# A change to a kernel

A Trainium2 kernel in raw Bass. Each change is traced through the code before it is run; then its result is given, and at the end why.

## The inputs

From the reference program:

~~~python
D_MODEL = 1024
BATCH = 1
SEQ = 256
DEPTH = 2
CTX_LEN = 256
GRID_W = 64
HALF_W = D_MODEL // 2
OUT_W = 2 * HALF_W
NA_HEADS = 8
NA_HD = HALF_W // NA_HEADS
NA_WIN_ROWS = 8
NA_WIN_COLS = 16
DN_HEADS = 4
DN_DK = HALF_W // DN_HEADS
DN_DV = DN_DK
WA_HEADS = 8
WA_KV_HEADS = 2
WA_GROUP = WA_HEADS // WA_KV_HEADS
WA_HD = HALF_W // WA_HEADS
WINDOW = 128
SSD_HEADS = 8
SSD_HD = HALF_W // SSD_HEADS
SSD_INNER = SSD_HEADS * SSD_HD
SSD_GROUPS = 2
SSD_STATE = 128
CHUNK = 64
CONV_K = 5
ROPE_BASE = 10000.0
EPS = 1e-6
NEG_INF = -1e30
FF_DENSE = 2816
N_EXPERTS = 8
TOP_K = 2
FF_EXPERT = 3584
N_EVEN = (DEPTH + 1) // 2
N_ODD = DEPTH // 2
EV_SIZES = (NA_HEADS * NA_HD, NA_HEADS * NA_HD, NA_HEADS * NA_HD, DN_HEADS * DN_DK, DN_HEADS * DN_DK, DN_HEADS * DN_DV, DN_HEADS * DN_DV, 4 * DN_HEADS)
EV_IN = sum(EV_SIZES)
OD_IN = sum(OD_SIZES)
kernel_name = 'hybrid_natten_deltanet_swa_ssd_moe_dit'
F32 = jnp.float32
~~~

The reference program's inputs, by name, type and shape:

~~~text
x: float32 [1, 256, 1024]
c: float32 [1, 1024]
ctx: float32 [1, 256, 1024]
c_ctx: float32 [1024]
ada_w: float32 [2, 1024, 6144]
ada_b: float32 [2, 6144]
norm_w: float32 [2, 4, 1024]
ev_w_in: float32 [1, 1024, 3600]
ev_w_out: float32 [1, 1024, 1024]
na_rpb: float32 [1, 8, 15, 31]
dn_conv: float32 [1, 5, 1536]
dn_a_log: float32 [1, 2, 4]
dn_dt_bias: float32 [1, 2, 4]
dn_norm: float32 [1, 128]
ffn_w1: float32 [1, 1024, 2816]
ffn_w3: float32 [1, 1024, 2816]
ffn_w2: float32 [1, 2816, 1024]
od_w_in: float32 [1, 1024, 2320]
od_w_out: float32 [1, 1024, 1024]
wa_sink: float32 [1, 8]
ssd_conv: float32 [1, 5, 1024]
ssd_a_log: float32 [1, 2, 8]
ssd_dt_bias: float32 [1, 2, 8]
ssd_d: float32 [1, 8]
ssd_norm: float32 [1, 512]
moe_router: float32 [1, 1024, 8]
moe_w1: float32 [1, 8, 1024, 3584]
moe_w3: float32 [1, 8, 1024, 3584]
moe_w2: float32 [1, 8, 3584, 1024]
~~~

## The kernel

This version passes the check below. Parts that the changes do not touch are left out, as marked.

~~~python
from contextlib import ExitStack
import concourse.bass as bass
from concourse import mybir
F32 = mybir.dt.float32
F32R = mybir.dt.float32r
U32 = mybir.dt.uint32
ALU = mybir.AluOpType
ACT = mybir.ActivationFunctionType
AX = mybir.AxisListType
P = 128
D = 1024
KD = D // P
# ... lines 13 to 30 left out
def build(nc, t, out):
    with ExitStack() as ctx:
# ... lines 33 to 104 left out
        GROUPS = [(l, g) for l in range(2) for g in range(3)]
        n_deferred = (len(GROUPS) - 1) * KD
        MODS = {0: ((0, 0), (1, 1)), 1: ((1, 2),), 2: ((0, 3),)}
        GATES = {1: (0, 1, 0), 2: (1, 3, 1)}
        stage, abias, anorm = sb("ada_stage", [P, 512]), sb("ada_bias_rows", [P, 512]), sb("ada_norm_rows", [P, 512])
        scP = small[:, 384:640].rearrange("p (k m) -> p k m", k=KD)
        rows = hT[:, 0:2, 0:P]
        adaw = [t["ada_w"][l].rearrange("(k p) n -> p k n", p=P) for l in range(2)]
        s_x, s_const, s_rows, s_misc = sem("x_in"), sem("const_in"), sem("rows_in"), sem("small_in")
        s_first, s_ring = [sem(f"ada_first{k}") for k in range(KD)], [sem(f"ada_ring{i}") for i in range(3)]
        s_tr, s_trc, s_zero, s_sc, s_mh = (sem(x) for x in ("rows_transposed", "cols_copied", "ada_zeroed", "silu_c", "minus_half_set"))
        s_ab, s_au, s_ast, s_at, s_am, s_mg = (sem(f"ada_{x}") for x in
            ("bias_in", "slot_used", "staged", "turned", "cols_made", "gates_made"))
        s_g_out, s_g_in = sem("gate_stored"), sem("gate_spread")
        gate_dram = nc.dram_tensor("gate_rows_dram", (2, 2, 2, D), F32, kind="Internal").ap()
        def ada_bias_landed(n):
            return sum(16 * (4 + 2 * (g in GATES)) for _, g in GROUPS[:n + 1])
        def ada_gates_made(n):
            return sum(g in GATES for _, g in GROUPS[:n + 1])
        def ada_load_bias(sp, n):
            l, g = GROUPS[n]
            for j in range(4):
                a = g * ONE + j * 512
                sp.dma_start(abias[32 * j:32 * j + 2, :], t["ada_b"][l:l + 1, a:a + 512].to_broadcast([2, 512])).then_inc(s_ab, 16)
            if g in GATES:
                half, i, _ = GATES[g]
                for jj in range(2):
                    j = 2 * half + jj
                    sp.dma_start(anorm[32 * j:32 * j + 2, :], t["norm_w"][l, i:i + 1, jj * 512:jj * 512 + 512].to_broadcast([2, 512])).then_inc(s_ab, 16)
        def ada_load_slot(sp, m):
            n, k = divmod(m, KD)
            l, g = GROUPS[n + 1]
            if m >= 3:
                sp.wait_ge(s_au, KD + m - 2)
            sp.dma_start(RING[m % 3], adaw[l][:, k, g * ONE:g * ONE + ONE]).then_inc(s_ring[m % 3], 16)
        def ada_store_gates(sp, n):
            l, g = GROUPS[n]
            if g in GATES:
                half, _, which = GATES[g]
                sp.wait_ge(s_mg, ada_gates_made(n))
                for jj in range(2):
                    j = 2 * half + jj
                    sp.dma_start(gate_dram[l, which, :, jj * 512:jj * 512 + 512], stage[32 * j:32 * j + 2, :]).then_inc(s_g_out, 16)
        def ada_product(pe, slot, k):
            for j in range(4):
                mm = pe.matmul(bank[7][32 * j:32 * j + 32, :], scP[:, k, :], slot[:, 512 * j:512 * j + 512], start=(k == 0), stop=(k == KD - 1))
            mm.then_inc(s_au, 1)
        def ada_slot(pe, m):
            n, k = divmod(m, KD)
            if k == 0:
                pe.wait_ge(s_am, n + 1)
            pe.wait_ge(s_ring[m % 3], 16 * (m // 3) + 16)
            ada_product(pe, RING[m % 3], k)
        def ada_turn(pe, n):
            pe.wait_ge(s_ast, n + 1)
            for b in range(4):
                mm = pe.transpose(bank[7][:, b * P:b * P + P], stage[:, b * P:b * P + P], ident)
            mm.then_inc(s_at, 1)
        def ada_stage_rows(dve, n):
            dve.wait_ge(s_au, KD * (n + 1))
            dve.wait_ge(s_ab, ada_bias_landed(n))
            if n and ada_gates_made(n - 1):
                dve.wait_ge(s_g_out, 32 * ada_gates_made(n - 1))
            dve.tensor_tensor(stage[:, :], bank[7][:, :], abias[:, :], ALU.add).then_inc(s_ast, 1)
        def ada_cols(dve, n):
            l, g = GROUPS[n]
            dve.wait_ge(s_at, n + 1)
            turned = bank[7][:, :].rearrange("p (m j c) -> p j m c", m=4, j=4)
            for half, j in MODS[g]:
                of = turned[:, 2 * half:2 * half + 2, :, :]
                if j % 2 == 0:
                    ins = dve.tensor_copy(modc[:, l, j, :, :].rearrange("p (a m) v -> p a m v", a=2), of[:, :, :, 0:2])
                else:
                    w = cols[:, 0, (l * 4 + j - 1) * 8:(l * 4 + j) * 8].rearrange("p (a m) -> p a m", a=2)
                    for v in range(2):
                        ins = dve.scalar_tensor_tensor(modc[:, l, j, :, v].rearrange("p (a m) -> p a m", a=2), of[:, :, :, v], 1.0, w, ALU.add, ALU.mult)
            ins.then_inc(s_am, 1)
            if g in GATES:
                dve.tensor_tensor(stage[:, :], stage[:, :], anorm[:, :], ALU.mult).then_inc(s_mg, 1)
        def ada_close_group(sp, n):
            ada_store_gates(sp, n)
# ... lines 186 to 209 stand in the diff
                    ada_close_group(sp, n + 1)
            ada_store_gates(sp, len(GROUPS) - 1)
        s_wi0 = [sem(f"in_w{i}") for i in range(3)]
        WIN = t["ev_w_in"].rearrange("(k p) n -> p k n", p=P)
        NWR, WCH = 3, 14
        ORDER = (6, 7, 8, 9, 10, 11, 2, 3, 4, 5, 0, 1, 12, 13)
        WR = [cut(a, KD, 256) for a in (20576, 24672, 8192)]
        WRH = [cut(a + 2048, KD, 256) for a in (20576, 24672, 8192)]
        wg = sb_split("gate_weights", KD * 16, [P, KD, 16])
        s_wg = sem("gate_w")
        def load_in(sp, p):
            c = ORDER[p]
            sp.dma_start(WR[p % NWR], WIN[:, :, c * 256:c * 256 + 256]).then_inc(s_wi0[p % NWR], 16)
        xn0 = G[:, 0:4, :]
        sq0 = catT[:, :, :].rearrange("p (t a) b -> p t (a b)", t=4)
        s_sqa, s_sqv, s_r, s_xa, s_xv, s_tp, s_va, s_vd, s_hh = (sem(f"l0_mix_{x}") for x in
            ("squares_act", "squares_dve", "rms", "xn_act", "xn_dve", "turned", "modulated_act", "modulated_dve", "high"))
        ss0, r0 = small[:, 0:4], small[:, 4:8]
        shift0, scale0 = modc[:, 0, 0, :, :], modc[:, 0, 1, :, :]
        with nc.Block() as block:
            @block.sync
            def _(sp):
                sp.dma_start(rows[44:52, 1, :], t["c"].rearrange("a (k p) -> (a k) p", p=P)).then_inc(s_rows, 16)
                sp.dma_start(rows[52:60, 1, :], t["c_ctx"].rearrange("a (k p) -> (a k) p", p=P)).then_inc(s_rows, 16)
                sp.dma_start(rows[0:64, 0, :], t["norm_w"].rearrange("l i (k p) -> (l i k) p", p=P)).then_inc(s_rows, 16)
                sp.dma_start(rows[64:124, 0, :], t["dn_conv"].rearrange("t (c p) -> (t c) p", p=P)).then_inc(s_rows, 16)
                sp.dma_start(rows[124:125, 0, :], t["dn_norm"]).then_inc(s_rows, 16)
                sp.dma_start(rows[0:40, 1, :], t["ssd_conv"].rearrange("t (c p) -> (t c) p", p=P)).then_inc(s_rows, 16)
                sp.dma_start(rows[40:44, 1, :], t["ssd_norm"].rearrange("a (c p) -> (a c) p", p=P)).then_inc(s_rows, 16)
                sp.dma_start(C[:, :], t["const"]).then_inc(s_const, 16)
                sp.dma_start(X[:, 0:2, :], t["x"].rearrange("(t p) d -> p t d", p=P)).then_inc(s_x, 16)
                sp.dma_start(X[:, 2:4, :], t["ctx"].rearrange("(t p) d -> p t d", p=P)).then_inc(s_x, 16)
                for k in range(KD):
                    sp.dma_start(FIRST[k], adaw[0][:, k, 0:ONE]).then_inc(s_first[k], 16)
                    if k == 3:
                        sp.wait_ge(s_zero, 1)
                        ada_load_bias(sp, 0)
                for p in range(NWR):
                    if p == 2:
                        sp.wait_ge(s_au, KD)
                    load_in(sp, p)
                sp.dma_start(wg[:, :, :], WIN[:, :, 3584:3600]).then_inc(s_wg, 16)
                sp.dma_start(gbias[0:8, 0:1], t["dn_dt_bias"]).then_inc(s_misc, 16)
                sp.dma_start(gbias[0:8, 1:2], t["dn_a_log"]).then_inc(s_misc, 16)
                sp.dma_start(gbias[:, 2:3], t["ssd_dt_bias"]).then_inc(s_misc, 16)
                sp.dma_start(gbias[:, 3:4], t["ssd_a_log"]).then_inc(s_misc, 16)
                sp.dma_start(rowcol[:, 0:8], t["wa_sink"].to_broadcast([P, 8])).then_inc(s_misc, 16)
                sp.dma_start(rowcol[:, 8:16], t["ssd_d"].to_broadcast([P, 8])).then_inc(s_misc, 16)
                sp.wait_ge(s_misc, 96)
            @block.gpsimd
            def _(pool):
                link = linker(pool, "pool")
                pool.memset(scP, 0.0).then_inc(s_sc, 1)
                pool.memset(abias[:, :], 0.0)
                pool.memset(anorm[:, :], 1.0).then_inc(s_zero, 1)
                pool.wait_ge(s_sqa, 3)
                pool.wait_ge(s_sqv, 1)
                pool.wait_ge(s_mh, 1)
                link(pool.tensor_scalar(r0, ss0, 1.0 / D, EPS, ALU.mult, ALU.add))
                pool.tensor_tensor(r0, r0, mhalf[:, 0:4], ALU.pow).then_inc(s_r, 1)
            @block.tensor
            def _(pe):
                pe.wait_ge(s_const, 16)
                pe.wait_ge(s_rows, 112)
                pe.transpose(bank[6][:, 0:125], rows[0:125, 0, :], ident[0:125, 0:125])
                pe.transpose(bank[6][:, 128:188], rows[0:60, 1, :], ident[0:60, 0:60]).then_inc(s_tr, 1)
                def turn(k):
                    for i in range(4):
                        if k == 0:
                            pe.wait_ge(s_xa, i // 2 + 1) if i % 2 == 0 else pe.wait_ge(s_xv, 1 + (i + 1) // 2)
                        mm = pe.transpose(bank[k][:, i * P:(i + 1) * P], xn0[:, i, k * P:(k + 1) * P], ident)
                    mm.then_inc(s_tp, 1)
                pe.wait_ge(s_trc, 1)
                for k in range(KD - 1):
                    turn(k)
                pe.wait_ge(s_sc, 2)
                for k in range(KD):
                    pe.wait_ge(s_first[k], 16)
                    ada_product(pe, FIRST[k], k)
                ada_turn(pe, 0)
                pe.wait_ge(s_am, 1)
                turn(KD - 1)
            @block.vector
            def _(dve):
# ... lines 294 to 306 left out
                ada_stage_rows(dve, 0)
                ada_cols(dve, 0)
                dve.wait_ge(s_am, 1)
# ... lines 310 to 319 left out
            def _(act):
# ... lines 321 to 329 left out
                act.wait_ge(s_am, 1)
# ... lines 331 to 399 left out
                @block.vector
                def _(dve):
                    link = linker(dve, "dve")
                    def maximum(j):
                        lo = 0 if jobs[j][0] < 2 else 256
                        dve.wait_ge(s_s, j + 1)
                        if sink_of:
                            link(dve.tensor_reduce(nm[:, j % 3:j % 3 + 1], bank[j % 3][:, lo:512], AX.X, ALU.max))
                            dve.tensor_scalar(nm[:, j % 3:j % 3 + 1], nm[:, j % 3:j % 3 + 1], sink_of(*jobs[j][1:]), -1.0,
                                              ALU.max, ALU.mult).then_inc(s_m, 1)
                        else:
                            dve.tensor_reduce(nm[:, j % 3:j % 3 + 1], bank[j % 3][:, lo:512], AX.X, ALU.max, negate=True).then_inc(s_m, 1)
                    def normalise(j):
                        lo = 0 if jobs[j][0] < 2 else 256
                        m = j % 3
                        dve.wait_ge(s_e, j + 1)
                        if sink_of:
                            link(dve.tensor_tensor(rs[:, m:m + 1], rs[:, m:m + 1], sk[:, m:m + 1], ALU.add))
                        link(dve.reciprocal(ri[:, m:m + 1], rs[:, m:m + 1]))
                        dve.tensor_scalar(prob[:, m, lo:512], prob[:, m, lo:512], ri[:, m:m + 1], None, ALU.mult).then_inc(s_n, 1)
                    def copy_o(j):
                        tile, c, _ = jobs[2 * j]
                        dve.wait_ge(s_o, 2 * j + 2)
                        dve.tensor_copy(catT[:, c, tile * P:tile * P + P], bank[5 + j % 2][:, 0:P]).then_inc(s_oc, 1)
                    for j in range(n_jobs + 5):
                        if j < n_jobs:
                            maximum(j)
                        if 1 <= j <= n_jobs:
                            normalise(j - 1)
                        if j < n_jobs:
                            dve_beside(dve, j)
                        if j >= 5 and j % 2 == 1:
                            copy_o((j - 5) // 2)
                    if dve_after:
                        dve_after(dve)
                @block.scalar
                def _(act):
                    def expo(j):
                        m = j % 3
                        lo = 0 if jobs[j][0] < 2 else 256
                        act.wait_ge(s_m, j + 1)
                        if j >= 3:
                            act.wait_ge(s_t, j - 2)
                        if sink_of:
                            act.activation(sk[:, m:m + 1], sink_of(*jobs[j][1:]), ACT.Exp, bias=nm[:, m:m + 1])
                        act.activation(prob[:, m, lo:512], bank[m][:, lo:512], ACT.Exp, bias=nm[:, m:m + 1],
                                       accum_out=rs[:, m:m + 1]).then_inc(s_e, 1)
                    def copy_t(j):
                        lo = 0 if jobs[j][0] < 2 else 256
                        act.wait_ge(s_t, j + 1)
                        if j >= 2:
                            act.wait_ge(s_o, j - 1)
                        act.activation(probT[:, j % 2, lo:512], bank[3 + j % 2][:, lo:512], ACT.Copy).then_inc(s_tc, 1)
                    for j in range(n_jobs + 2):
                        if j < n_jobs:
                            expo(j)
                            act_beside(act, j)
                        if j >= 2:
                            copy_t(j - 2)
                    act_after(act)
        nqT, nkT, V, zT = cut(0, 4, NTOK), cut(2048, 4, NTOK), cut(4096, T, 512), cut(6144, 4, NTOK)
        CX = cut(14336, 12, 2, 260)
        FX = cut(14336, 12, 520)[:, :, 0:NTOK]
        conv_tmp, sq = cut(12288, 2, NTOK), cut(13312, 2, NTOK)
        RL = small[:, 64:96]
        natb = cut(23136, 2, 8, 256)
        graw = catT[0:16, 4:8, :]
        wgh = small[:, 256:384].rearrange("p (k n) -> p k n", k=KD)
        s_wi = s_wi0
        s_pj, s_pe_a, s_pe_v, s_bias_in, s_ih, s_il = (sem(x) for x in
            ("in_product", "in_copied_act", "in_copied_dve", "nat_bias_in", "in_w_high", "in_w_low"))
        s_pad = sem("conv_pads")
        in_jobs = [(p, m) for p in range(WCH) for m in range(4 if ORDER[p] in (4, 5) else 2)]
        made = [sum(pp <= p for pp, _ in in_jobs) for p in range(WCH)]
        PAIRS = 6
        s_cd, s_si, s_sq, s_ssp, s_srow, s_stu, s_sse, s_rl = (sem(f"dn_{x}") for x in
            ("convolved", "conv_silu", "squares", "norm_sums", "norm_rows", "norm_rows_turned", "norm_sums_eps", "rnorm"))
        with nc.Block() as block:
            @block.sync
            def _(sp):
# ... lines 480 to 493 stand in the diff
                pool.memset(CX[:, :, :, 0:2], 0.0).then_inc(s_pad, 1)
                pool.memset(CX[:, :, :, 258:260], 0.0).then_inc(s_pad, 1)
                for c in range(8):
                    pool.wait_ge(s_si, c + 1)
                    if c >= 2:
                        pool.wait_ge(s_ssp, c - 1)
                    pool.tensor_tensor(sq[:, c % 2, :], FX[:, c, :], FX[:, c, :], ALU.mult).then_inc(s_sq, 1)
                pool.wait_ge(s_sse, 1)
                link(pool.tensor_tensor(RL, RL, mhalf[:, 0:32], ALU.pow))
                queries = RL.rearrange("p (i c) -> p i c", c=8)[:, :, 0:4]
                pool.tensor_scalar(queries, queries, float(P) ** -0.5, None, ALU.mult).then_inc(s_rl, 1)
            @block.tensor
            def _(pe):
                def sums(q):
                    for c in (2 * q, 2 * q + 1):
                        pe.wait_ge(s_sq, c + 1)
                        pe.matmul(bank[6][0:8, :], cst("eighth")[:, 7 - c:15 - c], sq[:, c % 2, :], start=(c == 0), stop=(c == 7)).then_inc(s_ssp, 1)
                def turn_sums():
                    pe.wait_ge(s_srow, 1)
                    for i in range(T):
                        mm = pe.transpose(bank[6][:, 8 * i:8 * i + 8], sq[0:8, 0, i * P:i * P + P], ident[0:8, 0:8])
                    mm.then_inc(s_stu, 1)
                for j, (p, m) in enumerate(in_jobs):
                    s, c = p % NWR, ORDER[p]
                    if m == 0:
                        if 3 <= p < 7:
# ... lines 520 to 530 stand in the diff
                        st, sp_ = k == 0, k == KD - 1
                        x = slice(m * P, m * P + P)
                        if c in (4, 5):
                            mm = split_matmul(pe, bank[j % 6][:, 0:256], (hT[:, k, x], catT[:, k, x]), (WRH[s][:, k, :], WR[s][:, k, :]), st, sp_)
                        else:
                            mm = split_matmul(pe, bank[j % 6][:, :], (WRH[s][:, k, x], WR[s][:, k, x]), (hT[:, k, :], catT[:, k, :]), st, sp_)
# ... lines 537 to 543 stand in the diff
                        mm = split_matmul(pe, bank[6 + g][0:8, :], (wgh[:, k, x], wg[:, k, x]), (hT[:, k, :], catT[:, k, :]), k == 0, k == KD - 1)
                mm.then_inc(s_pj, 1)
            def evacuate(eng, parity, s_done, p):
                for j, (pp, m) in enumerate(in_jobs):
                    if pp != p or j % 2 != parity:
                        continue
                    eng.wait_ge(s_pj, j + 1)
                    b, scale, c = bank[j % 6][:, :], 1.0, ORDER[p]
                    f = (c % 2) * 2 + m
                    if c < 2:
                        dst, scale = nqT[:, f, :], 0.125
                    elif c < 4:
                        dst = nkT[:, f, :]
                    elif c < 6:
                        dst, b = V[:, m, (c % 2) * 256:(c % 2) * 256 + 256], b[:, 0:256]
                    elif c < 12:
                        dst, b = CX[:, 2 * (c - 6) + m, :, 2:258], b.rearrange("p (s n) -> p s n", s=2)
                    else:
                        dst = zT[:, f, :]
                    if parity == 0:
                        ins = eng.activation(dst, b, ACT.Copy, scale=scale)
                    else:
                        ins = eng.tensor_scalar(dst, b, scale, None, ALU.mult)
                    ins.then_inc(s_done, 1)
            @block.scalar
            def _(act):
                def split(p):
                    if p < WCH:
                        act.wait_ge(s_wi[p % NWR], 16 * (p // NWR) + 16)
                        high(act, WRH[p % NWR], WR[p % NWR]).then_inc(s_ih, 1)
                    elif p == WCH:
                        act.wait_ge(s_wg, 16)
                        high(act, wgh, wg[:, :, :]).then_inc(s_ih, 1)
                def conv_silu(q):
                    act.wait_ge(s_cd, 10 * q + 10)
                    for m in range(2):
                        act.activation(FX[:, 2 * q + m, :], conv_tmp[:, m, :], ACT.Silu).then_inc(s_si, 1)
                split(0)
                split(1)
                for p in range(WCH):
                    evacuate(act, 0, s_pe_a, p)
                    split(p + 2)
                    if 1 <= p <= PAIRS:
                        conv_silu(p - 1)
                    if p == 8:
                        act.wait_ge(s_ssp, 8)
                        act.activation(sq[0:8, 0, :], bank[6][0:8, :], ACT.Copy).then_inc(s_srow, 1)
                act.wait_ge(s_pj, len(in_jobs) + 1)
                act.activation(graw[0:8, 0, :], bank[6][0:8, :], ACT.Copy)
                act.activation(graw[0:8, 1, :], bank[7][0:8, :], ACT.Copy)
            @block.vector
            def _(dve):
                def split(p):
                    if p <= WCH:
                        dve.wait_ge(s_ih, p + 1)
                        v, hi = (WR[p % NWR], WRH[p % NWR]) if p < WCH else (wg[:, :, :], wgh)
                        low(dve, v, hi).then_inc(s_il, 1)
                def convolve_pair(q):
                    halves = lambda v: v.rearrange("p (s n) -> p s n", s=2)
                    dve.wait_ge(s_pad, 2)
                    dve.wait_ge(s_pe_a, q + 1)
                    dve.wait_ge(s_pe_v, q + 1)
                    if q:
                        dve.wait_ge(s_si, 2 * q)
                    for k in range(TAPS):
                        for m in range(2):
                            c, a = 2 * q + m, halves(conv_tmp[:, m, :])
                            if k == 0:
                                dve.tensor_scalar(a, CX[:, c, :, 0:256], DNCONV(0, c), None, ALU.mult).then_inc(s_cd, 1)
                            else:
                                dve.wait_ge(s_cd, 10 * q + 2 * (k - 1) + m + 1)
                                dve.scalar_tensor_tensor(a, CX[:, c, :, k:k + 256], DNCONV(k, c), a, ALU.mult, ALU.add).then_inc(s_cd, 1)
                split(0)
                split(1)
# ... lines 618 to 626 stand in the diff
                    if p == 9:
                        dve.wait_ge(s_stu, 1)
                        dve.tensor_scalar(RL, bank[6][:, 0:32], EPS, None, ALU.add).then_inc(s_sse, 1)
        def convolve(tag, n, n_pool, src, dst, tap_col, tmp):
            s_cp, s_cd, s_si = sem(f"{tag}_convolved_pool"), sem(f"{tag}_convolved_dve"), sem(f"{tag}_conv_silu")
            POOL_STEPS = 2 * TAPS - 1
            def view(v):
                return v.rearrange("p (s n) -> p s n", s=2)
            def on_pool(pool):
                for c in range(n_pool):
                    a = view(dst[:, c, :])
                    pool.tensor_scalar(a, src[:, c, :, 0:256], tap_col(0, c), None, ALU.mult).then_inc(s_cp, 1)
                    for k in range(1, TAPS):
                        m = view(tmp[:, k % 2, :])
                        pool.tensor_scalar(m, src[:, c, :, k:k + 256], tap_col(k, c), None, ALU.mult).then_inc(s_cp, 1)
                        pool.wait_ge(s_cp, POOL_STEPS * c + 2 * k)
                        pool.tensor_tensor(a, a, m, ALU.add).then_inc(s_cp, 1)
            def on_dve(dve, first, last):
                for step in range(first, min(last, (n - n_pool) * TAPS)):
                    c, k = n_pool + step // TAPS, step % TAPS
                    a = view(dst[:, c, :])
                    if k == 0:
                        dve.tensor_scalar(a, src[:, c, :, 0:256], tap_col(0, c), None, ALU.mult).then_inc(s_cd, 1)
                    else:
                        dve.wait_ge(s_cd, step)
                        dve.scalar_tensor_tensor(a, src[:, c, :, k:k + 256], tap_col(k, c), a, ALU.mult, ALU.add).then_inc(s_cd, 1)
            def on_act(act):
                for c in range(n):
                    act.wait_ge(s_cp, POOL_STEPS * (c + 1)) if c < n_pool else act.wait_ge(s_cd, TAPS * (c - n_pool + 1))
                    act.activation(dst[:, c, :], dst[:, c, :], ACT.Silu).then_inc(s_si, 1)
            return on_pool, on_dve, on_act, s_si
        def gate_rows(tag, n, x, bias, alog, out_dt, out_g, sigmoid=None):
            s_1, s_2 = sem(f"{tag}_dve"), sem(f"{tag}_act")
            e, u, lnu, w = (hT[0:n, i, :] for i in range(4))
            a = gbias[0:n, 6:7]
            def on_dve(dve, step):
                if step in (2, 3):
                    return
                k = step if step < 2 else step - 2
                if k > 10:
                    return
                if k:
                    dve.wait_ge(s_1, k)
                if k == 0:
                    ins = dve.tensor_scalar(x, x, bias, None, ALU.add)
                elif k == 1:
                    ins = dve.scalar_tensor_tensor(e, x, -1.0, x, ALU.mult, ALU.min)
                elif k == 2:
                    dve.wait_ge(s_2, 1)
                    ins = dve.tensor_scalar(u, e, 1.0, None, ALU.add)
                elif k == 3:
                    ins = dve.tensor_scalar(w, u, 1.0, None, ALU.subtract)
                elif k == 4:
                    ins = dve.tensor_tensor(e, e, w, ALU.subtract)
                elif k == 5:
                    ins = dve.reciprocal(w, u)
                elif k == 6:
                    ins = dve.tensor_tensor(e, e, w, ALU.mult)
                elif k == 7:
                    dve.wait_ge(s_2, 2)
                    ins = dve.tensor_tensor(e, e, lnu, ALU.add)
                elif k == 8:
                    ins = dve.scalar_tensor_tensor(out_dt, x, 0.0, e, ALU.max, ALU.add)
                elif k == 9:
                    dve.wait_ge(s_2, 3)
                    ins = dve.tensor_scalar(a, a, -1.0, None, ALU.mult)
                else:
                    ins = dve.tensor_scalar(out_g, out_dt, a, None, ALU.mult)
                ins.then_inc(s_1, 1)
            def on_act(act, step):
                if step == 3:
                    act.wait_ge(s_1, 2)
                    act.activation(e, e, ACT.Exp).then_inc(s_2, 1)
                elif step == 6:
                    act.wait_ge(s_1, 3)
                    act.activation(lnu, u, ACT.Ln).then_inc(s_2, 1)
                    act.activation(a, alog, ACT.Exp).then_inc(s_2, 1)
            def finish(act):
                if sigmoid is not None:
                    act.activation(sigmoid, sigmoid, ACT.Sigmoid)
# ... lines 707 to 731 left out
        with nc.Block() as block:
            @block.sync
            def _(sp):
                sp.wait_ge(s_g_out, 32 * ada_gates_made(len(GROUPS) - 1))
                for n, (l, j, v) in enumerate(((0, 0, 0), (0, 1, 0), (1, 0, 0), (1, 1, 0), (0, 0, 1), (0, 1, 1))):
# ... lines 737 to 751 left out
        def columns_and_turns(tag, n_raw, raw, cols_out, n_g, gs, gc, ngc, gl, ekd, exps, after, turned):
# ... lines 753 to 756 left out
            with nc.Block() as block:
                @block.tensor
                def _(pe):
                    for g, r in enumerate(raw):
# ... lines 761 to 763 left out
                    def turn(j):
                        if j >= 4:
                            pe.wait_ge((s_kva, s_kvv)[j % 2], (j - 4) // 2 + 1)
                        for b, src in enumerate(turned[j][0]):
# ... lines 768 to 788 left out
                def _(dve):
                    link = linker(dve, "dve")
                    dve.wait_ge(s_gt, 1)
                    for g, dst in enumerate(cols_out):
# ... lines 793 to 821 left out
        s_bs, s_kb, s_lm, s_pd, s_pa, s_pq, s_dt, s_am, s_qm = (sem(f"dn_{x}") for x in
            ("beta_spread", "beta_keys", "level_masks", "log_decay", "kk", "kq", "decay", "a_masked", "q_masked"))
        with nc.Block() as block:
# ... lines 825 to 828 left out
            def _(pe):
# ... lines 830 to 837 left out
                for g in range(8):
# ... lines 839 to 846 left out
                    if g >= 2:
                        pe.wait_ge(s_am, g - 1)
# ... lines 849 to 868 left out
            def _(dve):
# ... lines 870 to 872 left out
                for g in range(8):
                    dve.wait_ge(s_dt, g + 1)
                    dve.wait_ge(s_pa, g + 1)
                    dve.tensor_tensor(AT[:, g, :], bank[2 + g % 2][:, :], DT[:, g % 2, :], ALU.mult).then_inc(s_am, 1)
# ... lines 877 to 892 left out
        with nc.Block() as block:
# ... lines 894 to 900 left out
            def _(pe):
                def first(l, g):
# ... lines 903 to 905 left out
                    elif g % 2 == 0:
# ... lines 907 to 946 left out
            def _(dve):
# ... lines 948 to 958 left out
                for m in range(8 * (LEVELS - 1)):
# ... lines 960 to 966 left out
                    odd_blocks(l + 1, {1: (1,), 2: (3,), 5: (5,), 7: (7,)}.get(g, ()))
# ... lines 968 to 1120 left out
        def token_tail(tag, l, which, gate_lat, gate_ctx, base, s_y):
# ... lines 1122 to 1132 left out
            def normed(act, i):
                if i >= 2:
                    act.wait_ge(s_tp, KD * (i - 1))
                for half, h in enumerate(halves):
# ... lines 1137 to 1150 left out
            def add(dve, i):
# ... lines 1152 to 1155 left out
                for half, h in enumerate(halves):
                    dve.scalar_tensor_tensor(tmp[:, h], bank[2 * i + half][:, :], rr[:, i:i + 1], gate[:, h], ALU.mult, ALU.mult).then_inc(s_stt, 1)
                for half, h in enumerate(halves):
# ... lines 1159 to 1213 left out
        def load_13(sp, n):
            for m, w in enumerate((w1v, w3v)):
# ... lines 1216 to 1246 left out
        with nc.Block() as block:
# ... lines 1248 to 1288 left out
            def _(pe):
                def out_tile(i):
                    for half, o in enumerate(halves):
# ... lines 1292 to 1326 left out
                for n in range(2, NF):
                    for m, s_h in enumerate((s_h1, s_h3)):
# ... lines 1329 to 1353 left out
                for j, (kind, i, p, at_) in enumerate(od_jobs):
# ... lines 1355 to 1361 left out
                    elif j >= 4:
                        pe.wait_ge((s_dma, s_dmv)[j % 2], j // 2 + 1)
                    b, s = bank[j % 8], p % NOD
                    for tile in range(T if kind == "v" else 1):
                        for k in range(KD):
# ... lines 1367 to 1371 left out
                            elif kind == "v":
                                mm = split_matmul(pe, b[:, tile * P:tile * P + P], x(h, tile * P, P), x(w, at_, P), st, sp_)
                            elif kind == "z":
                                mm = split_matmul(pe, b[:, 0:256], x(h, i * P, P), x(w, 0, 256), st, sp_)
                            elif kind == "dt":
# ... lines 1377 to 1380 left out
            def od_copy(eng, parity, s_done, chunk):
                for j, (kind, i, p, at_) in enumerate(od_jobs):
# ... lines 1383 to 1388 left out
                    elif kind == "k":
                        dst = kT
                    elif kind == "v":
                        dst = V1.rearrange("p t n -> p (t n)")
                    elif kind == "z":
                        dst, b = Z1[:, i, at_ * 256:at_ * 256 + 256], b[:, 0:256]
                    elif kind == "conv":
# ... lines 1396 to 1403 left out
            def _(act):
# ... lines 1405 to 1435 left out
                for n in range(NF):
# ... lines 1437 to 1443 left out
                    elif n == NF - 2:
# ... lines 1445 to 1466 left out
            def _(dve):
# ... lines 1468 to 1481 left out
                for step, (half, k) in enumerate(out_steps):
# ... lines 1483 to 1497 left out
                for n in range(NF):
# ... lines 1499 to 1504 left out
                    elif n == NF - 2:
# ... lines 1506 to 1580 left out
        with nc.Block() as block:
            @block.gpsimd
            def _(pool):
                pool.memset(H, 0.0).then_inc(s_h0, 1)
                pool.wait_ge(s_h0, 1)
                for n, (i, d, tile) in enumerate(ssd_steps):
# ... lines 1587 to 1596 left out
            def _(pe):
                for n, (i, d, tile) in enumerate(ssd_steps):
# ... lines 1599 to 1647 left out
            def _(dve):
# ... lines 1649 to 1651 left out
                for n, (i, d, tile) in enumerate(ssd_steps):
# ... lines 1653 to 1761 left out
        def experts(r):
# ... lines 1763 to 1769 left out
            def load(sp, kind, e, c):
                src = at_expert((w1e, w3e, w2e)[kind], e).rearrange("p a k f -> p (a k) f")
                for h in range(2):
# ... lines 1773 to 1776 left out
                    elif not (isinstance(e, int) and NB * e + c == 0):
# ... lines 1778 to 1815 left out
            if r == 0:
# ... lines 1817 to 1830 left out
                def front_pe(pe):
                    for i in range(2):
                        for half, o in enumerate(halves):
# ... lines 1834 to 1867 left out
                def front_act(act):
# ... lines 1869 to 1880 left out
                    def normed(i):
                        for half, h in enumerate(halves):
# ... lines 1883 to 1902 left out
                def front_dve(dve):
                    link = linker(dve, "dve")
                    for step, (half, k) in enumerate(steps):
# ... lines 1906 to 1910 left out
                    def add(i):
# ... lines 1912 to 1914 left out
                        for half, h in enumerate(halves):
                            dve.scalar_tensor_tensor(tmp1[:, h], bank[2 * i + half][:, :], rr[:, i:i + 1], G[:, 2, h], ALU.mult, ALU.mult).then_inc(s_stt, 1)
                        for half, h in enumerate(halves):
# ... lines 1918 to 2286 left out
~~~

## The check

Each version is built for the chip and then run in the instruction-level simulator with its race detector on. The run must end, and the outputs must be finite and agree with the reference within bounds. A version can fail by a data race, a semaphore race, a deadlock, NaN or inf, wrong values, a read of memory that it has not written, or a refusal by the build. The simulator fills memory that was never written with NaN and refuses most reads of bytes that still belong to an earlier tile.

## Change 1, to the kernel above

~~~diff
--- before.py
+++ after.py
@@ -186,24 +186,26 @@
             if n + 1 < len(GROUPS):
                 sp.wait_ge(s_ast, n + 1)
                 ada_load_bias(sp, n + 1)
-        IN_SLOTS = {p: (2 * i, 2 * i + 1) for i, p in enumerate((1, 2, 3, 4, 7, 8, 9, 10))}
-        IN_STAGE, IN_TURN = {5: 1, 11: 2}, {6: 1, 12: 2}
-        IN_LOADS = {p: (2 * i + 3, 2 * i + 4) for i, p in enumerate((1, 2, 3, 4, 7, 8, 9, 10))}
+        SLOTS_OF = (3, 3, 2)
+        IN_SLOTS = {p: tuple(range(8 * ((p - 1) // 3) + 3 * ((p - 1) % 3), 8 * ((p - 1) // 3) + 3 * ((p - 1) % 3) + SLOTS_OF[(p - 1) % 3]))
+                    for p in range(1, 13)}
+        IN_STAGE, IN_TURN = {3: 1, 6: 2, 9: 3, 12: 4}, {4: 1, 7: 2, 10: 3, 13: 4}
+        IN_LOADS = {p: tuple(m + 3 for m in IN_SLOTS[p]) for p in IN_SLOTS}
         n_group_jobs = 10
         def ada_pe_beside(pe, it):
             n, d = divmod(it, n_group_jobs)
-            if n < 3 and d < KD:
-                ada_slot(pe, KD * (n + 2) + d)
-            elif n < 3 and d == n_group_jobs - 1:
-                ada_turn(pe, n + 3)
+            if n < 1 and d < KD:
+                ada_slot(pe, KD * (n + 4) + d)
+            elif n < 1 and d == n_group_jobs - 1:
+                ada_turn(pe, n + 5)
         def ada_dve_beside(dve, it):
             n, d = divmod(it, n_group_jobs)
-            if n < 3 and d == n_group_jobs - 2:
-                ada_stage_rows(dve, n + 3)
-            elif n < 3 and d == n_group_jobs - 1:
-                ada_cols(dve, n + 3)
+            if n < 1 and d == n_group_jobs - 2:
+                ada_stage_rows(dve, n + 5)
+            elif n < 1 and d == n_group_jobs - 1:
+                ada_cols(dve, n + 5)
         def ada_sp_beside(sp):
-            for m in range(19, n_deferred):
+            for m in range(35, n_deferred):
                 ada_load_slot(sp, m)
                 n, k = divmod(m - 2, KD)
                 if k == KD - 1:
@@ -480,14 +482,15 @@
                 ada_load_bias(sp, 1)
                 for m in range(3):
                     ada_load_slot(sp, m)
-                for p in range(WCH - NWR):
+                for p in range(WCH - 1):
                     for m in IN_LOADS.get(p, ()):
                         ada_load_slot(sp, m)
-                    sp.wait_ge(s_pj, made[p])
-                    load_in(sp, p + NWR)
-                    if p == 6:
-                        ada_close_group(sp, 1)
-                ada_close_group(sp, 2)
+                    if p < WCH - NWR:
+                        sp.wait_ge(s_pj, made[p])
+                        load_in(sp, p + NWR)
+                    if p in (3, 6, 9):
+                        ada_close_group(sp, p // 3)
+                ada_close_group(sp, 4)
             @block.gpsimd
             def _(pool):
                 link = linker(pool, "pool")
@@ -520,11 +523,12 @@
                             sums(p - 3)
                         elif p == 10:
                             turn_sums()
-                        for n in IN_SLOTS.get(p, ()):
-                            ada_slot(pe, n)
                         if p in IN_TURN:
                             ada_turn(pe, IN_TURN[p])
                         pe.wait_ge(s_il, p + 1)
+                    if m == (p in IN_TURN):
+                        for n in IN_SLOTS.get(p, ()):
+                            ada_slot(pe, n)
                     if j >= 6:
                         pe.wait_ge((s_pe_a, s_pe_v)[j % 2], (j - 6) // 2 + 1)
                     for k in range(KD):
@@ -537,7 +541,7 @@
                     mm.then_inc(s_pj, 1)
                 pe.wait_ge(s_il, WCH + 1)
                 pe.wait_ge(s_sse, 1)
-                pe.wait_ge(s_am, 3)
+                pe.wait_ge(s_am, 5)
                 for g in range(2):
                     x = slice(8 * g, 8 * g + 8)
                     for k in range(KD):
@@ -618,9 +622,9 @@
                 for p in range(WCH):
                     if p in IN_STAGE:
                         ada_stage_rows(dve, IN_STAGE[p])
-                    if p in IN_TURN:
-                        ada_cols(dve, IN_TURN[p])
                     evacuate(dve, 1, s_pe_v, p)
+                    if p + 1 in IN_TURN:
+                        ada_cols(dve, IN_TURN[p + 1])
                     if p < PAIRS:
                         convolve_pair(p)
                     split(p + 2)
~~~

### Trace

1. Hunks, in order.
- Hunk 1: `IN_SLOTS` now covers p=1..12 with counts 3,3,2. `IN_STAGE`={3:1,6:2,9:3,12:4}, `IN_TURN`={4:1,7:2,10:3,13:4}, `IN_LOADS` = slot+3. The attention helpers shrink to group 5 (slots 32..39), and `ada_sp_beside` starts at 35. It touches RING, bank 7, `stage`, `abias`, `anorm`, s_au, s_ring, s_ast, s_at, s_am and s_mg.
- Hunk 2: the SP loop runs p=0..12, with `load_in` only for p<11. Groups are closed at p=3,6,9 and group 4 after the loop.
- Hunk 3: on PE the turn precedes `wait s_il`. The slots follow it, at m=0, or at m=1 where p is in `IN_TURN`.
- Hunk 4: the gate product waits for s_am 5 (was 3).
- Hunk 5: on DVE `ada_cols` moves to the preceding p, after `evacuate`.

2. Slot table. 8*((p-1)//3)+3*((p-1)%3) gives p=1:(0,1,2), 2:(3,4,5), 3:(6,7), 4:(8,9,10), 5:(11,12,13), 6:(14,15), 7:(16,17,18), 8:(19,20,21), 9:(22,23), 10:(24,25,26), 11:(27,28,29), 12:(30,31). All 32 slots of groups 1..4 appear once, in order. Loads 0..2 stand before the loop, `IN_LOADS` gives 3..34, and attention loads 35..39. Every slot 0..39 is loaded once, and s_ring[m%3] reaches 16*(m//3)+16 as `ada_slot` expects.

3. Can a ring slot be overwritten while in use? `sp.wait_ge(s_au, KD + m - 2)` for m=3 is 9, which is group 0's 8 products plus slot 0. For m=34 it is 40, slot 31. The increment sits on the last of four matmuls, and the skill's TensorE page states that matmuls complete in program order. Each ring semaphore has one DMA in flight, because load m needs slot m-3 consumed. That avoids the mixed partial counts that the DMA page warns of. Closed.

4. First trips, for deadlock. PE p=1 consumes slots 0..2. SP p=1 loads 3,4,5 at s_au 9,10,11, then waits made[1]=4. PE p=2 consumes 3..5; SP p=2 loads 6,7,8 at s_au 12..14. PE p=3 runs sums(0), waits s_il 4 (DVE split(3) at its p=1), then takes slots 6,7, so s_au=16. DVE p=3 `ada_stage_rows(1)` waits exactly 16 and s_ab for group 1, which was loaded at the block's start. No cycle.

5. Does DVE waiting inside p=3 for PE's p=4 turn block PE? `ada_cols(dve, 1)` waits s_at 2. PE reaches p=4 after jobs 6,7, which need evacuations of jobs 0 and 1 only. At p=4 it runs sums(1), needing s_sq 4: pool needs s_si 4, which is ACT conv_silu(1) after DVE convolve_pair(1) at p=1. ACT reaches it at its p=2, after split(4), whose load SP issued at p=1. The turn then needs s_ast 2, already given at the start of DVE p=3. It comes before `wait_ge(s_il, p + 1)`, and s_il 5 comes from DVE p=2 anyway. Closed.

6. PE slot 8 sits before job (4,1) and waits s_am 2. DVE gives that after evacuating jobs of p=3 and the turn; it does not need job (4,1). `m == (p in IN_TURN)` compares 1 with True, so the slots run once; for p=13 the tuple is empty. Slot 8 was loaded at SP p=2, and 9,10 at SP p=3 (s_au 15,16), before that trip's close. Closed.

7. SP p=3: `load_in(6)` is issued before `ada_close_group(1)`, so split(6) cannot depend on the close. The close waits s_mg 1 (DVE p=3) and s_ast 2, then loads bias 2. `load_in(7)` comes at SP p=4, needed by DVE split(7) at p=5. DVE p=3 goes on to convolve_pair(3), needing s_si 6, which ACT gives at its p=3. No cycle.

8. Middle trip, p=6. Slots 14,15 make s_au 24, and `ada_stage_rows(2)` wants 24, s_ab for groups 0..2, and s_g_out 32. Both DMA sets were issued in close 1. sums(3) on PE needs convolve_pair(3), DVE p=3. The turn is at PE p=7, then slots 16..18 at m=1 with s_am 3. SP p=6 loaded 17,18 before close 2. Closed.

9. Trip p=9/10, where p=8 and 9 have four jobs. PE p=9 takes 22,23 at m=0: s_au 32, which `ada_stage_rows(3)` wants. Job 23 waits s_pe_v (17)//2+1=9, job 17, which DVE evacuates at p=8. PE p=10 does turn_sums before the turn. turn_sums needs s_srow from ACT p=8, which needs s_ssp 8, given at PE p=6. DVE p=9 meets `ada_cols(3)` first and s_stu later; PE gives s_stu first, then s_at 4, so both arrive. split(10) needs load 10, SP p=7, after close 2. Closed.

10. Last trips. PE p=12 takes 30,31: s_au 40. DVE p=12 stages group 4: s_ab(4) came from close 3 at SP p=9, s_g_out wanted 32*gates_made(3)=64. PE p=13 turns; DVE p=12 columns give s_am 5, and split(14) follows, giving s_il 15. The gate product's waits on s_il and s_am are 15 and 5, both met. SP p=11 loads 30..32 at s_au 36..38, p=12 loads 33,34 at 39,40. The last `load_in` is p=10 for 13. No deadlock.

11. Is bank 7 shared without order? Products, `stage_rows` (s_au), turn (s_ast), columns (s_at), next products (s_am) form one chain. The gate product writes bank[7][0:8] only after s_am 5, hence after `ada_cols(4)` read it. Each group's k=0 has start=True on four separate quadrants, so the has_written rule of the PSUM page is kept. sums use bank 6 and jobs 0..5. Closed.

12. Are `stage`, `abias` and `anorm` overwritten early? `stage` is rewritten after s_g_out of all prior gates and after the prior s_at. `abias` is reloaded after s_ast n+1. `anorm` for group 4 is written at close 3; its last reader, group 2's multiply, was waited for through s_mg 2 in close 2. Group 5's `anorm` comes after s_mg 3. The s_ab waits equal the total issued so far (group n+1's bias is issued only after s_ast n+1), so no later DMA can fill the count. Closed.

13. Attention: `KD * (n + 4) + d` is 32..39, `stage_rows(5)` wants s_au 48 and s_g_out 96, both reachable. `ada_slot(32)` waits s_am 5. In `ada_sp_beside` m-2 runs 33..37, with no k==7, so no group is closed there; close 4 already ran in the earlier block and loaded bias 5. `ada_store_gates(5)` remains, making s_g_out 128, the later wait. RING's place is not shown, but slots 16..18 were already held across the same interval before, with 32..34 held now. No suspicion survives.

14. Forecast: no fault found. The riskiest new access is PE's slot 8/16/24 product overwriting bank 7 amid the input jobs, right after DVE's moved column read. `pe.wait_ge(s_am, n + 1)` closes it, and the DVE order avoids a cycle. A pass is expected.

Verdict before the run: it passes the check (chance of passing: 90 in 100).

### Result

The version passed the check. It also gave the right result on a Trainium2 chip.

## Why change 1 passed

A near version deadlocked:

~~~text
DeadlockException: Deadlock detected!
simulate(): machine quiescent with 45 timeline(s) still parked — deadlock:
  core 0 I-1357: parked on SemWait { wait: SyncWait { sync_type: semaphore, id: 115, ant_name: Some("ada_ring0"), wait_mode: sem_ge_imm, wait_value: Some(176), wait_reg: None }, receive_overhead_ns: 29 }
  core 0 I-1602: parked on SemWait { wait: SyncWait { sync_type: semaphore, id: 144, ant_name: Some("in_product"), wait_mode: sem_ge_imm, wait_value: Some(29), wait_reg: None }, receive_overhead_ns: 8 }
[cut]
~~~

From that version to this one:

~~~diff
--- before.py
+++ after.py
@@ -483,9 +483,10 @@
                 for m in range(3):
                     ada_load_slot(sp, m)
-                for p in range(WCH - NWR):
+                for p in range(WCH - 1):
                     for m in IN_LOADS.get(p, ()):
                         ada_load_slot(sp, m)
-                    sp.wait_ge(s_pj, made[p])
-                    load_in(sp, p + NWR)
+                    if p < WCH - NWR:
+                        sp.wait_ge(s_pj, made[p])
+                        load_in(sp, p + NWR)
                     if p in (3, 6, 9):
                         ada_close_group(sp, p // 3)
~~~

The fragile point is the supply of ring slots at the end of the input projection. The new `IN_SLOTS` gives PE slots 24..26, 27..29 and 30,31 at p=10, 11 and 12. PE at p=12 therefore needs slot 30, for which `ada_slot` waits on `s_ring[0]` for 16*(30//3)+16 = 176.

`IN_LOADS` places the load of 30..32 at p=11 and of 33,34 at p=12. `for p in range(WCH - 1)` reaches both, and `if p < WCH - NWR` keeps `load_in` to p=0..10. Those loads wait for s_au 36..40, all reached by slots 27..31.

The near version looped over `range(WCH - NWR)`, p=0..10, so its last load was slot 29. Its message shows `ada_ring0` parked at 176, which is slot 30. The other printed wait, `in_product` at 29, is job 28, the first job of p=12, which PE issues only after slots 30 and 31; the waiter is likely ACT's `evacuate`. SP would likewise sit in `ada_close_group(sp, 4)`, whose first wait, s_mg 3, comes from `ada_cols(4)` after s_ast 5, and s_ast 5 needs s_au 40.

The deciding rule comes from the code: each slot consumed must have its load issued by a point SP can reach. Bank 7 stays ordered through s_au, s_ast, s_at and s_am.

The trace in hindsight. The forecast was right. Steps 2 and 10 decided it: step 2 counts every slot 0..39 loaded once, and step 10 places "SP p=11 loads 30..32 at s_au 36..38, p=12 loads 33,34 at 39,40", which is the part the near version lacked. Recounting `made`, the s_au targets, s_g_out 32, 64, 96 and 128, and the s_am waits gives the same numbers. Step 13 rests partly on left-out lines, since RING's addresses and the code between the two blocks are not printed; the passing run settles that doubt for the simulator, and the stated chip result was right too.

To carry over. When a change moves more prefetched ring slots into a producer-consumer loop, list every slot the consumer takes on its last trips and check that the producer's loop range reaches the trip that loads it.
